# A change to a kernel

A Trainium2 kernel in raw Bass. Each change is traced through the code before it is run; then its result is given, and at the end why.

## The inputs

From the reference program:

~~~python
D_MODEL = 1024
BATCH = 1
SEQ = 256
DEPTH = 2
CTX_LEN = 256
GRID_W = 64
GLA_HEADS = 4
GLA_DK = 64
GLA_DV = 128
GLA_KW = GLA_HEADS * GLA_DK
GLA_VW = GLA_HEADS * GLA_DV
DECAY_RANK = 16
GATE_NORMALIZER = 16.0
CHUNK = 64
CONV_CH = D_MODEL - GLA_VW
CONV_K = 3
MIX_W = GLA_VW + CONV_CH
PROJ_SIZES = (GLA_KW, GLA_KW, GLA_VW, GLA_VW, DECAY_RANK, DECAY_RANK, CONV_CH, CONV_CH, CONV_CH)
PROJ_W = sum(PROJ_SIZES)
D_FF = 2816
N_EXPERTS = 8
TOP_K = 2
D_FF_EXPERT = 3584
N_DENSE = (DEPTH + 1) // 2
N_MOE = DEPTH // 2
EPS = 1e-6
kernel_name = "hybrid_gla_shortconv_moe_dit"
_drawn_inputs = setup_inputs
def setup_inputs(seed: int = 0) -> dict:
    key = jax.random.key(seed)
    ks = iter(jax.random.split(key, 32))
    nrm = lambda shape, scale: jax.random.normal(next(ks), shape, jnp.float32) * scale
    gain = lambda shape: 1.0 + nrm(shape, 0.02)
    d = D_MODEL
    return {
        "x": nrm((BATCH, SEQ, d), 1.0),
        "c": nrm((BATCH, d), 1.0),
        "ctx": nrm((BATCH, CTX_LEN, d), 1.0),
        "c_ctx": nrm((d,), 1.0),
        "w_mod": nrm((DEPTH, d, 6 * d), d ** -0.5),
        "b_mod": nrm((DEPTH, 6 * d), 0.02),
        "g_mix_pre": gain((DEPTH, d)),
        "g_mix_post": gain((DEPTH, d)),
        "w_in": nrm((DEPTH, d, PROJ_W), d ** -0.5),
        "w_decay": nrm((DEPTH, 2, DECAY_RANK, GLA_KW), DECAY_RANK ** -0.5),
        "b_decay": nrm((DEPTH, 2, GLA_KW), 0.5),
        "gla_norm": gain((DEPTH, GLA_DV)),
        "conv_w": nrm((DEPTH, CONV_K, CONV_CH), CONV_K ** -0.5),
        "w_out": nrm((DEPTH, MIX_W, d), MIX_W ** -0.5),
        "g_ffn_pre": gain((DEPTH, d)),
        "g_ffn_post": gain((DEPTH, d)),
        "w1": nrm((N_DENSE, d, D_FF), d ** -0.5),
        "w3": nrm((N_DENSE, d, D_FF), d ** -0.5),
        "w2": nrm((N_DENSE, D_FF, d), D_FF ** -0.5),
        "w_router": nrm((N_MOE, d, N_EXPERTS), d ** -0.5),
        "e_w1": nrm((N_MOE, N_EXPERTS, d, D_FF_EXPERT), d ** -0.5),
        "e_w3": nrm((N_MOE, N_EXPERTS, d, D_FF_EXPERT), d ** -0.5),
        "e_w2": nrm((N_MOE, N_EXPERTS, D_FF_EXPERT, d), D_FF_EXPERT ** -0.5),
    }
def setup_inputs(seed=0):
    import zlib
    import numpy as np
    out = dict(_drawn_inputs(seed))
    spreads = {}
    factors = {'gla_norm': 4.047}
    for name, (base, spread) in spreads.items():
        noise = np.random.default_rng([zlib.crc32(name.encode()), seed]).standard_normal(out[name].shape)
        drawn = base * np.exp(spread * noise) if base else spread * noise
        out[name] = __import__('jax').numpy.asarray(drawn.astype(out[name].dtype))
    for name, factor in factors.items():
        out[name] = (out[name] * factor).astype(out[name].dtype)
    return out
~~~

## The kernel

This version passes the check below. Parts that the changes do not touch are left out, as marked.

~~~python
# ... lines 1 to 5 stand in the diff
F32 = mybir.dt.float32
BF16 = mybir.dt.bfloat16
F32R = mybir.dt.float32r
I32 = mybir.dt.int32
# ... lines 10 to 15 stand in the diff
D = 1024
KD = D // P
CTX, SEQ = 256, 256
TOK = CTX + SEQ
TT = SEQ // P
DEPTH = 2
HEADS, DK, DV = 4, 64, 128
# ... lines 23 to 35 left out
COL = {"qk": 0, "v": 512, "g": 1024, "a": 1536, "B": 1568, "C": 2080, "h": 2592}
BM, GMP, GMO, GFP, GFO, BD, GN, CW, CC, CX = 0, 48, 56, 64, 72, 80, 84, 85, 97, 105
VROWS = 113
MODS = {"start": ((0, 0), (0, 1), (0, 2), (0, 3)), "keys": ((0, 4), (0, 5)), "added": ((0, 6), (0, 7)),
# ... lines 40 to 42 left out
SLOTS = 4
# ... lines 44 to 46 left out
ROWS_AT = HIGH_AT + 3 * KD * P
RINGW = ROWS_AT + 1024
UNITS = 2 * JF
PAIRS = KD // 2
IN_UNITS = []
# ... lines 52 to 162 left out
def plan():
    uses = []
    turn = [0]
    def use(name, bank, *chunks):
        uses.append((name, bank, chunks))
    def rot():
        turn[0] += 1
        return (turn[0] - 1) % 4
    def mods(place, banks=None):
        at = [0]
        def nxt():
            at[0] += 1
            return rot() if banks is None else banks[(at[0] - 1) % len(banks)]
        chunks = MODS[place]
        for n, ch in enumerate(chunks):
            use(("mrow", *ch), nxt(), ("mod", *ch))
            if n:
                use(("mcol", *chunks[n - 1]), nxt())
        use(("mcol", *chunks[-1]), nxt())
# ... lines 182 to 195 stand in the diff
            use(("ssq", 2 * L), 4)
            mods("entry1", (6, 7))
        for m in range(RT):
            use(("q", L, m), rot(), ("qk", L))
        for m in range(RT):
            use(("k", L, m), rot(), ("qk", L))
        use(("a", L), rot(), ("a", L))
        for i in range(4):
            use(("z", L, i), rot())
        if L == 0:
            use(("vec", 1), 7)
        for g in range(NG):
            use(("v", L, g), rot(), ("v", L))
        for b in blocks:
            use(("P", L, 0, b), 4 + b)
        for s in range(len(LEVELS)):
            if s < 2:
                use(("g", L, 2 * s), rot(), ("g", L))
                use(("g", L, 2 * s + 1), rot(), ("g", L))
            else:
                for w in "ChB":
                    use((w, L, s - 2), rot(), (w, L))
            for b in blocks:
                use(("P", L, s + 1, b), 4 + b)
        mods("keys1" if L else "keys", (turn[0] % 4, (turn[0] + 1) % 4))
        for i in range(4):
            use(("kt", L, i), 4 + i)
# ... lines 223 to 245 left out
        use(("ssq", 2 * L + 1), 5)
        if L == 0:
            mods("entry", (6, 7))
            for j in range(JF):
                use(("ffg", j), rot(), ("ff", j // 2))
                use(("ffu", j), rot(), ("ff", j // 2))
            for half in range(2):
                for m in range(4):
                    use(("y2", 4 * half + m), 4 + m if half == 0 else rot(), *[("w2", half, i) for i in range(3)])
            use(("yss", 1), 4)
            mods("second", (5, 6, 7))
    for i in range(2):
        use(("gate", i), (4, 7)[i])
    use(("lg",), 6)
    for i in range(4):
        use(("ht", i), rot())
    use(("pos",), 7)
    for i in range(4):
        use(("out", i), (0, 1, 4, 5)[i])
    return uses
def hybrid_backbone(nc, x, c, ctx_in, c_ctx, w_mod, b_mod, g_mix_pre, g_mix_post, w_in, w_decay, b_decay, gla_norm,
# ... lines 267 to 269 left out
    chunk_order, chunk_last = [], {}
    count = [0] * 8
    for n, (name, bank, chunks) in enumerate(uses):
        tile_at[name], bank_of[name], nth_of[name] = n, bank, count[bank]
        count[bank] += 1
        for ch in chunks:
# ... lines 276 to 281 stand in the diff
    chunk_order.insert(chunk_order.index(("mod", *MODS["residual"][0])), ("ff", 0))
    for half in range(2):
        for i in range(2):
            chunk_last["w2", half, i] = tile_at["y2", 4 * half] - 3 + i
    slot_sum = [0] * SLOTS
    chunk_value, slot_of, chunk_before = {}, {}, {}
    last_chunk = [None] * SLOTS
# ... lines 289 to 295 stand in the diff
        def sb(name, shape, dt=F32):
            return stack.enter_context(nc.sbuf_tensor(name, shape, dt))
        def sem(name):
            return stack.enter_context(nc.semaphore(name))
# ... lines 300 to 304 left out
        xT = sb("xT", [P, KD, TOK])
# ... lines 306 to 318 left out
        vecs = sb("vecs", [P, DEPTH, VROWS])
        modv = sb("modv", [P, DEPTH, 6, KD, 2])
# ... lines 321 to 343 left out
        mrow = ring[:, ROWS_AT:ROWS_AT + 512]
# ... lines 345 to 377 left out
        before = part(6400, P)
# ... lines 379 to 392 left out
        vrow = part(13824, DEPTH, P)
# ... lines 394 to 404 left out
        def slot(name, of=ring):
            i = slot_of[name]
            return of[:, i * CHUNKW:(i + 1) * CHUNKW]
        tile_ready = sem("tile_ready")
        mod_order = [name[1:] for name, _, _ in uses if name[0] == "mrow"]
# ... lines 410 to 415 stand in the diff
        vrow_clear = sem("vrow_clear")
        iota_done = sem("iota_done")
        consts_done = sem("consts_done")
        csil_ready = sem("csil_ready")
# ... lines 420 to 423 left out
        mod_ready = sem("mod_ready")
# ... lines 425 to 444 left out
        vstep = sem("vector_step")
# ... lines 446 to 509 left out
        def wait_tile(eng, name):
            eng.wait_ge(tile_ready, tile_at[name] + 1)
        def wait_drained(eng, name):
            eng.wait_ge(drained[bank_of[name]], nth_of[name] + 1)
        def drains(ins, name):
            ins.then_inc(drained[bank_of[name]], 1)
        def bank(name):
            return ps[bank_of[name]]
# ... lines 518 to 525 left out
        def in_chunk(u):
            kind, L, i = IN_UNITS[u]
            return ("wo", L, i // 4) if kind == "y" else (kind, L)
        def in_words(u, of=ring):
            kind, L, i = IN_UNITS[u]
# ... lines 531 to 538 left out
        def wait_used(eng, u):
            kind, L, i = IN_UNITS[u]
# ... lines 541 to 546 left out
            else:
                wait_tile(eng, (kind, L, i))
# ... lines 549 to 592 left out
        def rows(w, a, n):
            return w[:, a:a + n].rearrange("(k p) n -> p k n", p=P)
# ... lines 595 to 603 left out
        def _(sp):
            for t in range(NG):
                src = ctx_in[0] if t < 2 else x[0]
                sp.dma_start(xrow[:, t, :], src[(t % 2) * P:(t % 2 + 1) * P, :]).then_inc(rows_in, 16)
            for ch in chunk_order:
                before_ = chunk_before[ch]
                if before_ is not None and before_[0] == "w2" and before_[2] < 2:
                    sp.wait_ge(w2_used, before_[1] * (JF - 1) + 8 * (before_[2] + 1))
                elif before_ is not None:
                    sp.wait_ge(tile_ready, chunk_last[before_] + 1)
                kind = ch[0]
# ... lines 615 to 621 stand in the diff
                elif kind in COL:
                    sp.dma_start(d3, rows(w_in[ch[1]], COL[kind], 512)).then_inc(full, 16)
                elif kind == "wo":
                    sp.dma_start(d3, rows(w_out[ch[1]], 512 * ch[2], 512)).then_inc(full, 16)
                elif kind == "ff":
                    d4 = dst.rearrange("p (w k n) -> p w k n", w=2, k=KD)
                    sp.dma_start(d4[:, 0], rows(w1[0], 256 * ch[1], 256)).then_inc(full, 16)
                    sp.dma_start(d4[:, 1], rows(w3[0], 256 * ch[1], 256)).then_inc(full, 16)
                else:
                    k0 = 8 * ch[2]
                    nk = min(8, JF - k0)
                    src = rows(w2[0][k0 * P:(k0 + nk) * P], 512 * ch[1], 512)
                    sp.dma_start(d3[:, 0:nk], src).then_inc(full, 16)
            for e in range(NE):
                expert = slice(0, 1)
                if e:
                    sp.wait_ge(order_ready, 1)
                    expert = bass.ds(sp.value_load(queue_i[0:1, 1, e:e + 1], min_val=0, max_val=NE - 1), 1)
                for key in ORDER:
                    s, turn_ = piece(e, key)
                    if turn_ == 0 and s < 2 * SLOTS:
                        sp.wait_ge(tile_ready, chunk_last[last_chunk[s // 2]] + 1)
                    elif turn_ == 0:
                        wait_tile(sp, ("mcol", 1, 11) if s == ESLOTS - 3 else ("y", 1, KD - 1))
                    else:
                        wait_free(sp, e * PER + PLACE[key] - ESLOTS)
                    dst = piece_words(e, key)
                    kind, n, i = key
                    if kind == "gu":
# ... lines 651 to 654 left out
                        sp.dma_start(dst.rearrange("p (k n) -> p k n", k=tiles), src).then_inc(piece_in[s], 16)
                    else:
                        r0 = n * BLK + i * 2 * P
                        src = e_w2[0, expert, r0:r0 + 2 * P, :].rearrange("e (p k) n -> p (e k n)", k=2)
                        sp.dma_start(dst, src).then_inc(piece_in[s], 16)
            for i in range(4):
                wait_drained(sp, ("out", i))
                sp.dma_start(out[0, (i // 2) * P:(i // 2 + 1) * P, (i % 2) * 512:(i % 2 + 1) * 512],
                             osb[:, i // 2, (i % 2) * 512:(i % 2 + 1) * 512]).then_inc(stored, 16)
            sp.wait_ge(stored, 64)
        @block.gpsimd
        def _(pool):
# ... lines 667 to 671 left out
            wait_drained(pool, ("y", DEPTH - 1, 0))
# ... lines 673 to 677 left out
        def _(pe):
            at = [0]
            def begin(name, ahead=0):
                assert tile_at[name] == at[0] + ahead, name
                if nth_of[name]:
                    pe.wait_ge(drained[bank_of[name]], nth_of[name])
                return bank(name)
# ... lines 685 to 687 left out
            def weights(ch, **dims):
                pe.wait_ge(chunk_in[slot_of[ch]], chunk_value[ch])
# ... lines 690 to 694 left out
            def add_square(name, k, tiles, n):
                if k == 0 and nth_of[name]:
                    pe.wait_ge(drained[bank_of[name]], nth_of[name])
                pe.wait_ge(sq_ready, nsq[0] + 1)
                ins = pe.matmul(bank(name)[:, 0:n], ones[:], sq[:, nsq[0] % 2, 0:n],
                                start=(k == 0), stop=(k == tiles - 1))
                if k < tiles - 1:
                    ins.then_inc(sq_used, 1)
                else:
                    assert tile_at[name] == at[0], name
                    end(ins)
                nsq[0] += 1
            def last_square(name, n):
                acc = begin(name)
                pe.wait_ge(sq_used, squares_used[name] + KD - 1)
                pe.matmul(acc[:, 0:n], ones[:], tmp[:, 0, 0:n], start=True, stop=False)
                nsq[0] += KD
                pe.wait_ge(sq_ready, nsq[0])
                end(pe.matmul(acc[:, 0:n], ones[:], sq[:, (nsq[0] - 1) % 2, 0:n], start=False, stop=True))
# ... lines 714 to 723 left out
            def mod_rows(layer, i):
                acc = begin(("mrow", layer, i))
                w = weights(("mod", layer, i))
                for kk in range(2):
                    for g in range(4):
                        k = 4 * kk + g
                        ins = pe.matmul(acc[32 * g:32 * g + 32, :], csil[:, k, :], w[:, k, :],
                                        start=(kk == 0), stop=(kk == 1), skip_group_check=True)
                end(ins)
            def mod_cols(layer, i):
                acc = begin(("mcol", layer, i))
                wait_drained(pe, ("mrow", layer, i))
                for m in range(4):
                    ins = pe.transpose(acc[:, m * P:(m + 1) * P], mrow[:, m * P:(m + 1) * P], ident[:])
                end(ins)
# ... lines 739 to 749 left out
            def project_in(name, unit, c0):
                acc = begin(name)
                high, low = in_unit(unit)
# ... lines 753 to 771 left out
            def vectors(L):
                pe.wait_ge(consts_in[L], 16 * 10)
                acc = begin(("vec", L))
# ... lines 775 to 777 left out
            pe.wait_ge(rows_in, 16 * NG)
            for k in range(KD):
                acc = begin(("xt", k))
                for t in range(NG):
# ... lines 782 to 795 stand in the diff
                n = TOK - c0
                groups = range(c0 // P, NG)
                if L:
# ... lines 799 to 806 stand in the diff
                              low[:, k % 2, i * P:(i + 1) * P]) for i, job in enumerate(jobs)]
                    ins = row_products(2 * L * KD + k, tiles, in_high[:, k, :], x_low[:, k, :], k == 0, k == KD - 1)
                    if k % 2 and k < KD - 1:
                        ins.then_inc(pair_used, 1)
                acc = begin(("a", L))
# ... lines 812 to 821 left out
                pe.wait_ge(wdec_in, 16 * 4 * DEPTH)
                for i in range(4):
                    acc = begin(("z", L, i))
# ... lines 825 to 828 left out
                accs = []
                for k in range(KD):
                    if k % 2 == 0:
                        high, low = in_unit(("v", L, k // 2))
                    for g in range(NG):
                        if k == 0:
                            accs.append(begin(("v", L, g), g))
# ... lines 836 to 842 left out
                def scores(s, key, query):
                    for pair in range(c0 // (2 * P), 2):
                        accs = [begin(("P", L, s, 2 * pair + odd), odd) for odd in range(2)]
# ... lines 846 to 898 left out
                for pairs in ((0,), (1,)) if L == 0 else ((0, 1),):
                    heads = [2 * r + p for r in pairs for p in range(2)]
                    accs = {h: begin(("o", L, h), 2 * L + i) for i, h in enumerate(heads)}
# ... lines 902 to 938 left out
                accs = []
# ... lines 940 to 949 left out
                if L == 0:
                    mods("entry")
                    first = range(3)
                    accs = [begin(unit_tile(u), u) for u in first]
# ... lines 954 to 965 left out
                    for half in range(2):
                        accs = []
# ... lines 968 to 1318 left out
        def _(act):
# ... lines 1320 to 1339 left out
            def step(ins):
                steps[0] += 1
                ins.then_inc(astep, 1)
                return steps[0]
            def square(src, n):
                i = n_sq[0]
                if i >= 2:
                    act.wait_ge(*sq_free[i - 2])
                act.activation(sq[:, i % 2, 0:n], src, ACT.Square).then_inc(sq_ready, 1)
                n_sq[0] += 1
            def inverse_rms(name, n, width):
                wait_tile(act, name)
                i = n_rs[0]
                if i >= 2:
                    act.wait_ge(*rs_free[i - 2])
                r = rs[:, i % 2, 0:n]
                drains(act.activation(r, bank(name)[:, 0:n], ACT.Ln, scale=1.0 / width, bias=eps[:]), name)
                wait_drained(act, name)
# ... lines 1358 to 1370 stand in the diff
                            ins = act.activation(high[:, k, cols], hT[:, k, cols], ACT.Identity,
                                                 scale=scale[:, k, w:w + 1], bias=shift[:, k, w:w + 1])
                        ins.then_inc(high_row, 1)
                    for w, cols in halves:
                        ins = act.activation(hT[:, k, cols], hT[:, k, cols], ACT.Identity,
                                             scale=scale[:, k, w:w + 1], bias=shift[:, k, w:w + 1])
                    ins.then_inc(h_ready, 1)
            def output_high(m):
                u = IN_AT_UNIT["y", 1, m]
                ch = in_chunk(u)
                act.wait_ge(chunk_in[slot_of[ch]], chunk_value[ch])
                wait_used(act, u - 3)
                act.copy(in_high_words(u), in_words(u)).then_inc(y1_high, 1)
            def gated(name, m, layer, s, c0):
                gate = modv[:, layer, s, m]
                src = bank(name)
                if c0 == 0:
                    act.activation(hT[:, m, 0:CTX], src[:, 0:CTX], ACT.Identity, scale=gate[:, 0:1])
                drains(act.activation(hT[:, m, CTX:], src[:, CTX - c0:TOK - c0], ACT.Identity, scale=gate[:, 1:2]), name)
# ... lines 1390 to 1419 stand in the diff
                v = vecs[:, L, :]
                if L:
                    for k in range(KD):
                        act.wait_ge(res_ready, (2 * L - 1) * KD + k + 1)
                        square(xT[:, k, :], TOK)
                    inverse_rms(("ssq", 2 * L), TOK, D)
                    take_rows(*MODS["entry1"])
                modulate(2 * L, L, 0, 0, in_high)
                if L == 0:
                    for layer in range(DEPTH):
                        load_decay(layer)
                    load_vectors(1)
                for m in range(RT):
                    wait_tile(act, ("q", L, m))
                    drains(act.mul(qT[:, m, c0:], bank(("q", L, m))[:, 0:n], DK ** -0.5), ("q", L, m))
                for m in range(RT):
                    wait_tile(act, ("k", L, m))
                    drains(act.copy(kT[:, m, :], bank(("k", L, m))[:]), ("k", L, m))
                for i in range(4):
                    wait_tile(act, ("z", L, i))
                    drains(act.activation(la[:, i // 2, i % 2, :], bank(("z", L, i))[:], ACT.Identity,
                                          bias=v[:, BD + i:BD + i + 1]), ("z", L, i))
# ... lines 1442 to 1450 left out
                act.activation(lvl[:, 0], lvl[:, 0], ACT.Ln, bias=one[:]).then_inc(lnz_ready, 1)
                for g in range(NG):
                    wait_tile(act, ("v", L, g))
                    drains(act.copy(vtok[:, g, :], bank(("v", L, g))[:]), ("v", L, g))
                for s in range(len(LEVELS)):
# ... lines 1456 to 1459 left out
                    if s < 2:
                        for m in (2 * s, 2 * s + 1):
                            wait_tile(act, ("g", L, m))
                            drains(act.copy(mixT[:, m, c0:], bank(("g", L, m))[:, 0:n]), ("g", L, m))
                    else:
# ... lines 1465 to 1467 left out
                        drains(act.copy(tmp[:, 0, 0:n], bank(("C", L, s - 2))[:, 0:n]), ("C", L, s - 2))
# ... lines 1469 to 1471 left out
                wait_tile(act, ("P", L, len(LEVELS), 3))
# ... lines 1473 to 1480 left out
                for i in range(4):
                    wait_tile(act, ("kt", L, i))
                    g0 = 2 * (i % 2)
                    drains(act.copy(kdt[:, i // 2, g0:g0 + 2, :],
# ... lines 1485 to 1523 left out
                if L == 0:
                    for j in range(JF):
# ... lines 1526 to 1528 left out
                        drains(act.activation(tmp[:, j % 2, :], bank(("ffg", j))[:], ACT.Silu), ("ffg", j))
# ... lines 1530 to 1539 left out
            for i in range(2):
                wait_tile(act, ("gate", i))
                drains(act.copy(gate_rows[:, 4 * i:4 * i + 4, :],
# ... lines 1543 to 1545 left out
            for i in range(4):
                wait_tile(act, ("ht", i))
                drains(act.copy(htok[:, i // 2, (i % 2) * 512:(i % 2 + 1) * 512], bank(("ht", i))[:]), ("ht", i))
            act.wait_ge(route_ready, 1)
            def take_gather(e, to):
                act.wait_ge(gather_ready, 2 * e + 2)
                act.copy(to[:, 4:8, :], ps[5][:].rearrange("p (m t) -> p m t", m=4)).then_inc(xsel_scalar, 1)
            def few(e):
# ... lines 1554 to 1556 left out
                for blocks in SPANS:
# ... lines 1558 to 1564 left out
                    for b in blocks:
                        act.wait_ge(turn_ready, e * STEPS + 2 * b + 2)
                        act.copy(eh[:, b % 2, 0:256], ps[6 + b % 2][:, 0:256]).then_inc(eh_ready, 2)
            def few_end(e):
                act.wait_ge(y_ready, STEPS * (e + 1))
                act.copy(yslot[0:FEW, 0:512], ps[0][0:FEW, :]).then_inc(y_scalar, STEPS)
            def mid(e):
                narrow_next = act.mark_branch_hint_location()
                def split(n):
                    if n < PER:
# ... lines 1575 to 1579 left out
                        act.copy(highs[at_ % HIGHS], piece_words(e, ORDER[n])).then_inc(high_ready, 1)
# ... lines 1581 to 1587 left out
                def turned(b):
                    act.wait_ge(turn_ready, e * STEPS + 2 * b + 2)
                    act.copy(eh_high[:, b % 2, :], ps[6 + b % 2][:]).then_inc(eh_ready, 2)
# ... lines 1591 to 1602 left out
                act.copy(yslot[:, 0:512], ps[0][:]).then_inc(y_scalar, STEPS)
                return narrow_next
            def big(e):
                act.sem_inc(high_ready, PER)
                take_gather(e, xsel)
                for blocks in SPANS:
# ... lines 1609 to 1614 left out
                    for t in range(2):
                        for b in blocks:
                            act.wait_ge(turn_ready, e * STEPS + big_step(b, t) + 1)
                            act.copy(big_eh[:, 2 * t + b % 2, :], ps[6 + b % 2][:]).then_inc(eh_ready, 1)
# ... lines 1619 to 1621 left out
            def rest():
# ... lines 1623 to 1628 left out
                act.activation(token_sums[:, 4:6], token_sums[:, 4:6], ACT.Ln, scale=1.0 / D,
                               bias=eps[:]).then_inc(token_ln, 1)
# ... lines 1631 to 1634 left out
        def _(dve):
            steps = [0]
            n_rs = [0]
            def step(ins):
                steps[0] += 1
                ins.then_inc(vstep, 1)
                return steps[0]
            def wait_step(n=None):
                dve.wait_ge(vstep, steps[0] if n is None else n)
# ... lines 1644 to 1653 left out
            for s, half in enumerate(LEVELS):
# ... lines 1655 to 1661 left out
            step(dve.tensor_scalar(band, iota_r, -0.5, None, ALU.is_gt))
            for edge in range(RANK, P, RANK):
                wait_step()
                step(dve.scalar_tensor_tensor(out=band, in0=iota_r, scalar=edge - 0.5, in1=band, op0=ALU.is_gt,
                                              op1=ALU.subtract))
# ... lines 1667 to 1675 stand in the diff
                return dve.tensor_tensor(dst, src, high, ALU.subtract)
            def split_unit(u):
                ch = ("ff", u // 4)
                dve.wait_ge(chunk_in[slot_of[ch]], chunk_value[ch])
                if 3 <= u < 6:
                    wait_tile(dve, ("y", 0, KD - 1))
                elif u >= 6:
# ... lines 1683 to 1686 left out
            def split_step(d):
                half, k = d // JF, d % JF
                ch = ("w2", half, k // 8)
                w = slot(ch).rearrange("p (k n) -> p k n", k=KD)[:, k % 8, :]
                w_low = slot(ch, ring_r).rearrange("p (k n) -> p k n", k=KD)[:, k % 8, :]
                if d in (2, 3):
                    wait_tile(dve, unit_tile(UNITS - 1))
                dve.wait_ge(chunk_in[slot_of[ch]], chunk_value[ch])
# ... lines 1695 to 1699 left out
                dve.wait_ge(vstep, steps[0] - 1)
                low_part(ff_low[d % 4], ffh[:, k, :], ff_high[d % 4].bitcast(F32)).then_inc(w2_split, 1)
                wait_step()
                low_part(w_low, w, w2_high[d % 4].bitcast(F32)).then_inc(w2_split, 1)
            def split_in(*units):
# ... lines 1705 to 1711 stand in the diff
                    wait_step()
                    low_part(in_words(u, ring_r), in_words(u), in_high_words(u).bitcast(F32)).then_inc(in_split, 1)
            def output_low(*tiles):
                for m in tiles:
# ... lines 1716 to 1722 left out
            def low_row(norm, k, low, high):
                dve.wait_ge(h_ready, KD * norm + k + 1)
                low_part(low[:, k, :], hT[:, k, :], high[:, k, :].bitcast(F32)).then_inc(x_split, 1)
            def divide(dst, src, r):
                dve.tensor_tensor(dst, src, r, ALU.mult).then_inc(scaled, 1)
# ... lines 1728 to 1731 left out
            def normalise(norm, c0, split=None, between=()):
                r = inverse(TOK - c0)
                for k in range(KD):
                    divide(hT[:, k, c0:], xT[:, k, c0:], r)
                    if split and k >= 2:
                        low_row(norm, k - 2, *split)
                    if k == 5:
                        split_in(*between)
# ... lines 1740 to 1742 left out
            def add_branch(post, names, c0):
# ... lines 1744 to 1748 left out
                for k in range(KD):
# ... lines 1750 to 1752 left out
                    dve.tensor_tensor(xT[:, k, c0:], xT[:, k, c0:], hT[:, k, c0:], ALU.add).then_inc(res_ready, 1)
            def add_one_square(name, k, n):
                acc = tmp[:, 0, 0:n]
                i = first_square[name] + k
                dve.wait_ge(sq_ready, i + 1)
                if k == 0:
                    ins = dve.tensor_copy(acc, sq[:, i % 2, 0:n])
                else:
                    dve.wait_ge(sq_used, squares_used[name] + k)
                    ins = dve.tensor_tensor(acc, acc, sq[:, i % 2, 0:n], ALU.add)
                ins.then_inc(sq_used, 1)
            def add_squares(name, n, between):
                for k in range(KD - 1):
                    add_one_square(name, k, n)
                    between(k)
            def take_mods(*chunks):
                for layer, i in chunks:
                    name = ("mcol", layer, i)
                    s, k0 = i // 2, 4 * (i % 2)
                    wait_drained(dve, ("vec", layer))
                    wait_tile(dve, name)
                    part_ = bank(name)[:].rearrange("p (m g j) -> p m j g", m=4, g=4)[:, :, 0:2, :]
                    dst = modv[:, layer, s, k0:k0 + 4, :]
                    drains(dve.tensor_reduce(dst, part_, AX_X, ALU.add), name)
                    wait_drained(dve, name)
                    bias = vecs[:, layer, BM + 4 * i:BM + 4 * i + 4].unsqueeze(2).broadcast_to([P, 4, 2])
                    gain = {1: GMP, 2: GMO, 4: GFP, 5: GFO}.get(s)
                    ins = dve.tensor_tensor(dst, dst, bias, ALU.add)
                    if gain is None:
                        ins.then_inc(mod_ready, 1)
                    else:
                        step(ins)
                        wait_step()
                        g = vecs[:, layer, gain + k0:gain + k0 + 4].unsqueeze(2).broadcast_to([P, 4, 2])
# ... lines 1787 to 1805 stand in the diff
                n = TOK - c0
                v = vecs[:, L, :]
                if L:
                    normalise(2 * L, 0, (x_low, in_high), (("qk", 1, 3),))
                    split_in(("v", 1, 0), ("v", 1, 1))
                    take_mods(*MODS["entry1"])
                wait_tile(dve, ("a", L))
                acc = bank(("a", L))
                step(dve.tensor_scalar(a2[:, 0, :], acc[:], rank_rows[:, 0:1], None, ALU.mult))
                drains(dve.tensor_scalar(a2[:, 1, :], acc[:], rank_rows[:, 1:2], None, ALU.mult), ("a", L))
                wait_step()
                split_in(("v", L, 2), ("v", L, 3))
# ... lines 1818 to 1823 left out
                for r in range(RT):
                    step(dve.tensor_tensor_scan(cum[:, 0, r, :], first0[:], la[:, 0, r, :], 0.0, ALU.mult, ALU.add))
                    step(dve.tensor_tensor_scan(cum[:, 1, r, ::-1], last0[:, ::-1], la[:, 1, r, ::-1], 0.0,
                                                ALU.mult, ALU.add))
# ... lines 1828 to 1838 left out
                        wait_tile(dve, ("P", L, s - 1, 3))
# ... lines 1840 to 1844 left out
                def take_scores(s):
                    for b in range(c0 // P, 4):
# ... lines 1847 to 1849 left out
                        if s == 0:
                            same = ident[:].unsqueeze(1).broadcast_to([P, 4, P])
                            drains(dve.scalar_tensor_tensor(out=att[:, b], in0=acc, scalar=2.0, in1=same,
                                                            op0=ALU.mult, op1=ALU.mult), name)
                        else:
                            wait_drained(dve, ("P", L, s - 1, b))
                            mask = masks[:, s - 1, :].unsqueeze(1).broadcast_to([P, 4, P])
                            drains(dve.copy_predicated(att[:, b], mask, acc), name)
                def conv(i):
# ... lines 1859 to 1862 left out
                    drains(dve.tensor_tensor(u, tmp[:, 0, 0:n], bank(dve_h)[:, 0:n], ALU.mult), dve_h)
                    wait_drained(dve, dve_h)
                    y = mixT[:, HEADS + i, c0:]
                    dve.tensor_scalar(y, u, v[:, CW + 4 + i:CW + 5 + i], None, ALU.mult).then_inc(conv_read, 1)
# ... lines 1867 to 1882 left out
                    drains(dve.tensor_tensor(y, y, bank(dve_b)[:, 0:n], ALU.mult), dve_b)
# ... lines 1884 to 1889 left out
                for s in range(len(LEVELS)):
# ... lines 1891 to 1894 left out
                    for side, t in ((0, qT), (1, kT)):
                        dve.wait_ge(decay_ready, 2 * (len(LEVELS) * L + s) + side + 1)
                        buf = lvl[:, s % 2, side, :, c0:]
                        dve.tensor_tensor(buf, buf, t[:, :, c0:], ALU.mult).then_inc(level_ready, 1)
# ... lines 1899 to 1902 left out
                wait_tile(dve, ("P", L, len(LEVELS) - 1, 3))
# ... lines 1904 to 1908 left out
                for d in range(2):
                    dve.wait_ge(state_exp, 6 * L + d + 1)
                    dve.tensor_tensor(lvl[:, 0, d], lvl[:, 0, d], kT, ALU.mult).then_inc(state_ops, 1)
                take_scores(len(LEVELS))
                for d in range(2):
                    dve.wait_ge(state_exp, 6 * L + d + 3)
                    dve.tensor_tensor(lvl[:, 1, d, :, c0:], lvl[:, 1, d, :, c0:], qT[:, :, c0:],
                                      ALU.mult).then_inc(state_ops, 1)
# ... lines 1917 to 1921 left out
                for d in range(2):
                    order = list(range(NCH)) if d == 0 else list(range(3, -1, -1)) + list(range(NCH - 1, 3, -1))
                    seen = set()
                    for at_, ch in enumerate(order):
# ... lines 1926 to 1933 left out
                        for r in range(RT):
                            add = acc[:, (2 * j + r) * DV:(2 * j + r + 1) * DV]
# ... lines 1936 to 1946 left out
                            if closes and r == RT - 1:
                                drains(ins, name)
# ... lines 1949 to 1958 left out
                def head(h):
# ... lines 1960 to 1964 left out
                    drains(dve.tensor_tensor(t, r, bank(name)[:, 0:n], ALU.mult), name)
                    wait_drained(dve, name)
                    dve.wait_ge(gate_ready, HEADS * L + h + 1)
                    dve.scalar_tensor_tensor(out=mixT[:, h, c0:], in0=t, scalar=v[:, GN:GN + 1], in1=mixT[:, h, c0:],
                                             op0=ALU.mult, op1=ALU.mult).then_inc(mix_ready, 1)
# ... lines 1970 to 1976 left out
                if L == 0:
                    split_in(("y", L, 0), ("y", L, 1))
                head(2)
                if L == 0:
                    split_in(("y", L, 2))
                head(3)
                if L == 0:
                    take_mods(*MODS["outputs"])
                def units_between(k):
                    if k + 3 < KD:
                        if L:
                            output_low(k + 3)
                        else:
                            split_in(("y", L, k + 3))
                    if L == 0 and k == KD - 3:
                        for u in range(3):
                            split_unit(u)
                add_squares(("yss", 2 * L), n, units_between)
                add_branch(2 * L, lambda k: ("y", L, k), c0)
                take_mods(*MODS["residual" if L == 0 else "last"])
                if L:
                    dve.wait_ge(mod_ready, 12 * DEPTH)
                    for k in range(KD):
                        ins = dve.tensor_scalar(gate_diag[:, k, :], ident[:], modv[:, 1, 5, k, 1:2], None, ALU.mult)
                    ins.then_inc(gate_diag_ready, 1)
                normalise(2 * L + 1, c0, None if L else (x_low, x_high))
                if L == 0:
                    take_mods(*MODS["entry"])
                    for j in range(JF):
# ... lines 2006 to 2013 left out
                        drains(dve.tensor_tensor(ffh[:, j, :], tmp[:, j % 2, :], bank(("ffu", j))[:], ALU.mult),
                               ("ffu", j))
                    for d in range(2, 2 * JF):
                        split_step(d)
                        if d in range(JF + 5, JF + 13, 2):
                            add_one_square(("yss", 1), (d - JF - 5) // 2, TOK)
                    wait_step_used(dve, 2 * JF - 3)
                    split_in(("qk", 1, 0), ("qk", 1, 1), ("qk", 1, 2))
                    add_branch(1, lambda k: ("y2", k), 0)
                    take_mods(*MODS["second"])
# ... lines 2024 to 2030 left out
            drains(dve.tensor_copy(lg, bank(("lg",))[:, 0:TT * NE].rearrange("p (t e) -> p t e", t=TT)), ("lg",))
# ... lines 2032 to 2070 left out
            drains(dve.tensor_copy(cnt_i[:], acc[:, 2 * NE:3 * NE]), ("pos",))
# ... lines 2072 to 2077 left out
            def select(e):
                if e >= 2:
                    dve.wait_ge(sum_done, 4 * (e - 1))
                for t in range(TT):
# ... lines 2082 to 2085 left out
                    dve.tensor_scalar(selw[:, e % 2, t, :], slotno, one_hot, part_of,
                                      ALU.is_equal, ALU.mult).then_inc(sel_ready, 1)
# ... lines 2088 to 2136 left out
            def add_slots(e, banks=NEAR_SUMS):
                for i, (t, half) in enumerate(SUMS):
# ... lines 2139 to 2141 left out
                    dve.tensor_tensor(y, y, acc[:], ALU.add).then_inc(sum_done, 1)
            def few(e):
# ... lines 2144 to 2150 left out
                for b in range(NB):
# ... lines 2152 to 2154 left out
                    for q in range(2):
                        cols = slice(q * 256, (q + 1) * 256)
                        dve.tensor_tensor(hid[H * q:H * q + H, b % 2, 0:256], esg[H:2 * H, b % 2, cols],
                                          narrow_bank(b)[H:2 * H, cols], ALU.mult).then_inc(hid_ready, 1)
# ... lines 2159 to 2168 left out
            def mid(e):
# ... lines 2170 to 2177 left out
                def gate(b):
# ... lines 2179 to 2182 left out
                    dve.tensor_tensor(hid[:, b % 2, :], esg[:, b % 2, :], up_bank(b)[:],
                                      ALU.mult).then_inc(hid_ready, 2)
# ... lines 2185 to 2210 left out
            def big(e):
# ... lines 2212 to 2220 left out
                def add(s):
# ... lines 2222 to 2235 left out
                for s, blocks in enumerate(SPANS):
                    for t in range(2):
                        for b in blocks:
# ... lines 2239 to 2242 left out
                            dve.tensor_tensor(big_hid[:, 2 * t + b % 2, :], esg[:, b % 2, :], up[:],
                                              ALU.mult).then_inc(hid_ready, 1)
# ... lines 2245 to 2257 left out
            def rest():
                def gate_row(i):
                    cols = slice((i % 2) * 512, (i % 2 + 1) * 512)
                    dve.wait_ge(sum_done, 4 * (NE - 1) + SUMS.index((i // 2, i % 2)) + 1)
                    dve.tensor_tensor(osb[:, i // 2, cols].rearrange("p (k n) -> p k n", k=4),
                                      yacc[:, i // 2, cols].rearrange("p (k n) -> p k n", k=4),
                                      gate_rows[:, 4 * (i % 2):4 * (i % 2) + 4, :], ALU.mult).then_inc(y_gated, 1)
# ... lines 2265 to 2268 left out
                dve.tensor_reduce(token_sums[:, 4:6], sums_, AX_X, ALU.add).then_inc(token_sum_ready, 1)
# ... lines 2270 to 2272 left out
                for i in range(4):
# ... lines 2274 to 2276 left out
                    drains(dve.scalar_tensor_tensor(out=osb[:, i // 2, cols], in0=osb[:, i // 2, cols],
# ... lines 2278 to 2296 left out
~~~

## The check

Each version is built for the chip and then run in the instruction-level simulator with its race detector on. The run must end, and the outputs must be finite and agree with the reference within bounds. A version can fail by a data race, a semaphore race, a deadlock, NaN or inf, wrong values, a read of memory that it has not written, or a refusal by the build. The simulator fills memory that was never written with NaN and refuses most reads of bytes that still belong to an earlier tile.

## Change 1, to the kernel above

~~~diff
--- before.py
+++ after.py
@@ -1,5 +1,4 @@
 from contextlib import ExitStack
-from itertools import islice
 import numpy as np
 import concourse.bass as bass
 from concourse import mybir
@@ -10,6 +9,7 @@
 U8 = mybir.dt.uint8
 ALU = mybir.AluOpType
 ACT = mybir.ActivationFunctionType
+SILU = "silu_and_others"
 LOG_AND_EXP = "natural_log_exp_and_others"
 AX_X = mybir.AxisListType.X
 P = 128
@@ -182,14 +182,11 @@
     use(("vec", 0), 6)
     for k in range(KD):
         use(("xt", k), rot())
-    start = MODS["start"]
-    for n, ch in enumerate(start):
-        use(("mrow", *ch), rot(), ("mod", *ch))
-        if n:
-            use(("mcol", *start[n - 1]), rot())
-        if n == 2:
+    for q, ch in enumerate(MODS["start"]):
+        use(("mrow", *ch), 5, ("mod", *ch))
+        use(("mcol", *ch), 6 + q % 2)
+        if q == 0:
             use(("ssq", 0), 4)
-    use(("mcol", *start[-1]), rot())
     for L in range(DEPTH):
         blocks = range(4) if L == 0 else range(2, 4)
         if L:
@@ -276,6 +273,8 @@
             if ch not in chunk_last:
                 chunk_order.append(ch)
             chunk_last[ch] = n
+    chunk_order.remove(("qk", 0))
+    chunk_order.insert(1, ("qk", 0))
     chunk_order.remove(("ff", 0))
     chunk_order.remove(("qk", 1))
     chunk_order.insert(chunk_order.index(("mod", *MODS["second"][0])), ("qk", 1))
@@ -289,7 +288,7 @@
     for ch in chunk_order:
         i = min(range(SLOTS), key=lambda s: -1 if last_chunk[s] is None else chunk_last[last_chunk[s]])
         slot_of[ch], chunk_before[ch], last_chunk[i] = i, last_chunk[i], ch
-        slot_sum[i] += 32 if ch[0] == "ff" else 16
+        slot_sum[i] += 32 if ch[0] == "ff" or ch[0] == "mod" and ch[1:] in MODS["start"] else 16
         chunk_value[ch] = slot_sum[i]
     sums = [(name, 1 if name[0] == "oss" else KD) for name, _, _ in uses if name[0] in ("ssq", "oss", "yss")]
     with ExitStack() as stack:
@@ -410,6 +409,7 @@
         drained = [sem(f"bank{i}_drained") for i in range(8)]
         chunk_in = [sem(f"chunk_in{i}") for i in range(SLOTS)]
         rows_in = sem("rows_in")
+        pair_in = [sem(f"pair_in{p}") for p in range(PAIRS - 1)]
         consts_in = [sem(f"consts_in{i}") for i in range(DEPTH)]
         router_in = sem("router_in")
         wdec_in = sem("wdec_in")
@@ -615,7 +615,17 @@
                 dst = slot(ch)
                 full = chunk_in[slot_of[ch]]
                 d3 = dst.rearrange("p (k n) -> p k n", k=KD)
-                if kind == "mod":
+                if ch == ("qk", 0):
+                    continue
+                elif kind == "mod" and ch[1:] in MODS["start"]:
+                    p = ch[2]
+                    for half in range(2):
+                        sp.dma_start(d3[:, :, 256 * half:256 * (half + 1)],
+                                     rows(w_mod[0], D * half + 256 * p, 256)).then_inc(full, 16)
+                    qk = slot(("qk", 0)).rearrange("p (k n) -> p k n", k=KD)[:, 2 * p:2 * p + 2]
+                    qk_in = pair_in[p] if p < PAIRS - 1 else chunk_in[slot_of["qk", 0]]
+                    sp.dma_start(qk, rows(w_in[0][2 * p * P:(2 * p + 2) * P], COL["qk"], 512)).then_inc(qk_in, 16)
+                elif kind == "mod":
                     sp.dma_start(d3, rows(w_mod[ch[1]], 512 * ch[2], 512)).then_inc(full, 16)
                 elif kind == "a":
                     sp.dma_start(d3[:, :, 0:2 * RANK], rows(w_in[ch[1]], COL["a"], 2 * RANK)).then_inc(full, 16)
@@ -782,14 +792,9 @@
                     ins = pe.transpose(acc[:, t * P:(t + 1) * P], xrow[:, t, k * P:(k + 1) * P], ident[:])
                 end(ins)
             pe.wait_ge(csil_ready, 2)
-            start = MODS["start"]
-            for n, ch in enumerate(start):
-                mod_rows(*ch)
-                if n:
-                    mod_cols(*start[n - 1])
-                for k in range(3 * n, min(3 * n + 3, KD)):
-                    add_square(("ssq", 0), k, KD, TOK)
-            mod_cols(*start[-1])
+            mod_rows(*MODS["start"][0])
+            mod_cols(*MODS["start"][0])
+            last_square(("ssq", 0), TOK)
             pe.wait_ge(router_in, 16)
             for L in range(DEPTH):
                 c0 = first_col(L)
@@ -799,8 +804,15 @@
                     square_sum(("ssq", 2 * L), KD, TOK)
                     mods("entry1")
                 jobs = [("q", L, m, c0) for m in range(RT)] + [("k", L, m, 0) for m in range(RT)]
-                accs = [begin(job[0:3], i) for i, job in enumerate(jobs)]
+                late = MODS["start"][1:] if L == 0 else ()
+                if late:
+                    mod_rows(*late[0])
+                accs = [begin(job[0:3], i + (2 * len(late) - 1 if late else 0)) for i, job in enumerate(jobs)]
                 for k in range(KD):
+                    if late and k in (1, 3, 5):
+                        mod_cols(*late[k // 2])
+                    elif late and k in (2, 4):
+                        mod_rows(*late[k // 2])
                     if k % 2 == 0:
                         high, low = in_unit(("qk", L, k // 2))
                     tiles = [(accs[i][:, 0:TOK - job[3]], job[3], high[:, k % 2, i * P:(i + 1) * P],
@@ -1358,13 +1370,17 @@
                 act.activation(r, r, ACT.Exp, scale=-0.5).then_inc(rs_ready, 1)
                 n_rs[0] += 1
             def wait_mods(layer, s):
-                act.wait_ge(mod_ready, 12 * layer + 2 * s + 2)
+                act.wait_ge(mod_ready, len(MODS["start"]) + 12 * layer + 2 * s + 2)
             def modulate(norm, layer, s, c0, high=None):
                 scale, shift = modv[:, layer, s + 1], modv[:, layer, s]
                 halves = [(1, slice(CTX, TOK))] if c0 else [(0, slice(0, CTX)), (1, slice(CTX, TOK))]
                 for k in range(KD):
-                    if k in (0, 4):
-                        act.wait_ge(mod_ready, 12 * layer + 2 * s + 3 + k // 4)
+                    if norm == 0 and k % 2 == 0:
+                        if k:
+                            take_rows(MODS["start"][k // 2])
+                        act.wait_ge(mod_ready, k + 2)
+                    elif norm and k in (0, 4):
+                        act.wait_ge(mod_ready, len(MODS["start"]) + 12 * layer + 2 * s + 3 + k // 4)
                     act.wait_ge(scaled, 2 * KD * norm + k + 1)
                     if high is not None:
                         for w, cols in halves:
@@ -1390,30 +1406,27 @@
             def take_vectors(L):
                 wait_tile(act, ("vec", L))
                 drains(act.copy(vecs[:, L, :], bank(("vec", L))[:, 0:VROWS]), ("vec", L))
+            act.preload_act_table_set(SILU)
             take_vectors(0)
             wait_drained(act, ("vec", 0))
             act.wait_ge(consts_done, 1)
             act.activation(csil[:, :, 0], vecs[:, 0, CC:CC + 8], ACT.Silu).then_inc(csil_ready, 1)
             act.activation(csil[:, :, 1], vecs[:, 0, CX:CX + 8], ACT.Silu).then_inc(csil_ready, 1)
-            act.preload_act_table_set(LOG_AND_EXP)
             def take_rows(*chunks):
                 for layer, i in chunks:
                     wait_tile(act, ("mrow", layer, i))
                     if (layer, i) != (0, 0):
                         wait_tile(act, ("mcol", *mod_order[mod_order.index((layer, i)) - 1]))
                     drains(act.copy(mrow, bank(("mrow", layer, i))[:]), ("mrow", layer, i))
-            start_squares = iter(range(KD))
-            def start_square(n):
-                for k in islice(start_squares, n):
-                    wait_drained(act, ("xt", k))
-                    square(xT[:, k, :], TOK)
-            start_square(2)
-            for n, ch in enumerate(MODS["start"]):
-                take_rows(ch)
-                if n < 2:
-                    start_square(3)
-                elif n == 2:
-                    inverse_rms(("ssq", 0), TOK, D)
+            for k in range(KD):
+                if k % 2 == 0:
+                    wait_tile(act, ("xt", k + 1))
+                    drains(act.copy(xT[:, k + 1, :], bank(("xt", k + 1))[:]), ("xt", k + 1))
+                wait_drained(act, ("xt", k))
+                square(xT[:, k, :], TOK)
+            take_rows(MODS["start"][0])
+            act.preload_act_table_set(LOG_AND_EXP)
+            inverse_rms(("ssq", 0), TOK, D)
             for L in range(DEPTH):
                 c0 = first_col(L)
                 n = TOK - c0
@@ -1667,9 +1680,6 @@
             wait_step()
             step(dve.tensor_scalar(rank_rows[:, 0:1], band, -1.0, None, ALU.mult))
             step(dve.tensor_scalar(band, band, 1.0, None, ALU.add))
-            for k in range(KD):
-                wait_tile(dve, ("xt", k))
-                drains(dve.tensor_copy(xT[:, k, :], bank(("xt", k))[:]), ("xt", k))
             def high_part(dst, src):
                 return dve.tensor_copy(dst, src)
             def low_part(dst, src, high):
@@ -1705,7 +1715,10 @@
                 for unit in units:
                     u = IN_AT_UNIT[unit]
                     ch = in_chunk(u)
-                    dve.wait_ge(chunk_in[slot_of[ch]], chunk_value[ch])
+                    if unit[0:2] == ("qk", 0) and unit[2] < PAIRS - 1:
+                        dve.wait_ge(pair_in[unit[2]], 16)
+                    else:
+                        dve.wait_ge(chunk_in[slot_of[ch]], chunk_value[ch])
                     if u >= 3:
                         wait_used(dve, u - 3)
                     step(high_part(in_high_words(u), in_words(u)))
@@ -1787,19 +1800,46 @@
                         add = 1.0 if s in (1, 4) else 0.0
                         dve.scalar_tensor_tensor(out=dst, in0=dst, scalar=add, in1=g, op0=ALU.add,
                                                  op1=ALU.mult).then_inc(mod_ready, 1)
+            def take_pair(p):
+                name = ("mcol", 0, p)
+                wait_drained(dve, ("vec", 0))
+                wait_tile(dve, name)
+                part_ = bank(name)[:].rearrange("p (m g j) -> p m j g", m=4, g=4)[:, :, 0:2, :]
+                dst = [modv[:, 0, s, 2 * p:2 * p + 2, :] for s in range(2)]
+                step(dve.tensor_reduce(dst[1], part_[:, 2:4], AX_X, ALU.add))
+                drains(dve.tensor_reduce(dst[0], part_[:, 0:2], AX_X, ALU.add), name)
+                bias = [vecs[:, 0, BM + KD * s + 2 * p:BM + KD * s + 2 * p + 2].unsqueeze(2).broadcast_to([P, 2, 2])
+                        for s in range(2)]
+                wait_step()
+                step(dve.tensor_tensor(dst[1], dst[1], bias[1], ALU.add))
+                wait_drained(dve, name)
+                dve.tensor_tensor(dst[0], dst[0], bias[0], ALU.add).then_inc(mod_ready, 1)
+                wait_step()
+                g = vecs[:, 0, GMP + 2 * p:GMP + 2 * p + 2].unsqueeze(2).broadcast_to([P, 2, 2])
+                dve.scalar_tensor_tensor(out=dst[1], in0=dst[1], scalar=1.0, in1=g, op0=ALU.add,
+                                         op1=ALU.mult).then_inc(mod_ready, 1)
+            for k in range(0, KD, 2):
+                wait_tile(dve, ("xt", k))
+                drains(dve.tensor_copy(xT[:, k, :], bank(("xt", k))[:]), ("xt", k))
+                if k:
+                    add_one_square(("ssq", 0), k // 2 - 1, TOK)
+            for k in range(KD // 2 - 1, KD - 1):
+                add_one_square(("ssq", 0), k, TOK)
+            split_in(("qk", 0, 0))
+            take_pair(0)
             for k in range(KD):
                 wait_drained(dve, ("xt", k))
-            take_mods(*MODS["start"][0:2])
             r = inverse(TOK)
             for k in range(3):
                 divide(hT[:, k, :], xT[:, k, :], r)
-            take_mods(*MODS["start"][2:4])
             for p in range(PAIRS):
-                split_in(("qk", 0, p))
                 for k in (2 * p, 2 * p + 1):
                     low_row(0, k, x_low, in_high)
                     if k + 3 < KD:
                         divide(hT[:, k + 3, :], xT[:, k + 3, :], r)
+                if p < PAIRS - 1:
+                    take_pair(p + 1)
+                    split_in(("qk", 0, p + 1))
             split_in(("v", 0, 0), ("v", 0, 1))
             for L in range(DEPTH):
                 c0 = first_col(L)
~~~

### Trace

1. Hunks in order.
 - Imports: `islice` dropped, `SILU` added.
 - `plan()`: start tiles become `mrow` on bank 5, `mcol` on banks 6 and 7, `ssq` on bank 4.
 - `chunk_order`: `("qk", 0)` moves to index 1. `slot_sum`: 32 for start mods.
 - New semaphores `pair_in[0..2]`.
 - SP: each start mod chunk is two half DMAs plus a quarter of qk.
 - PE: one mod before layer 0, three inside the q/k loop; `last_square` for ssq 0.
 - ACT: `mod_ready` thresholds gain `len(MODS["start"])`; rows taken inside `modulate`; odd `xt` copies.
 - DVE: even `xt` copies, square adds, `split_in` on `pair_in`, `take_pair`.

2. Tile order. The plan gives vec0 (6), xt0..7 (0..3 twice), mrow0 (5), mcol0 (6), ssq0 (4), mrow1 (5), mcol1 (7), mrow2 (5), mcol2 (6), mrow3 (5), mcol3 (7), q0, q1, k0, k1 (0..3). On PE, after `mod_rows(*late[0])` the next tile is mcol1, with five tiles before q0; `2 * len(late) - 1` is 5. Then k=1 gives mcol1, k=2 mrow2, k=3 mcol2, k=4 mrow3, k=5 mcol3. The `begin` asserts hold. Eight `xt` turns leave rotation at 0, so q0 has bank 0 with `nth` 2.

3. Drains. Banks 0 and 2 hold even `xt`, drained by DVE; banks 1 and 3 hold odd `xt`, drained by ACT. Bank 6 goes vec0 (ACT), mcol0 (DVE), mcol2 (DVE); PE waits `drained[6]` at 1, then 2. No two engines increment one bank's semaphore concurrently, since PE's `begin` separates them.

4. Slots. The order is mod00, qk0, mod01, mod02, mod03. They take slots 0, 1, 2, 3, and mod03 replaces mod00 in slot 0 after `chunk_last[before_] + 1`, which is mrow0's tile. `chunk_in[0]` goes 32, then 64. Two halves add 16 each, and the weight wait asks for all 32. For qk, p=0..2 use separate semaphores, and p=3 gives `chunk_in[1]` 16, the only 16 counted for it. Could an intermediate value satisfy a wait? No: each wait is for a full total and mod03 is issued only after mrow0 consumed the first 32.

5. Contents. The halves read columns `256 * p` and `D + 256 * p`, so transposed blocks m=0,1 are shift for k=2p, 2p+1 and m=2,3 scale. `take_pair` sends `part_[:, 2:4]` to s=1 and `part_[:, 0:2]` to s=0. Bias row `BM + KD * s + 2 * p` equals the old `BM + 4 * i + m`. `GMP + 2 * p` and the 1.0 match s=1. Shapes are [P,2,2] throughout. The values agree.

6. Does the start of ACT and DVE deadlock? ACT square 2 waits for square 0 to be used; DVE adds square 0 after copying xt2, needing only `sq_ready` 1. ACT square 7 needs square 5 used, which DVE adds after sq_ready 6. `last_square` waits `sq_used` 7, matching DVE's seven increments, and `sq_ready` 8. The `sq_free` construction is left out; seven `sq_used` increments per sum are unchanged from the removed `add_square`. No cycle in what is printed.

7. Does the interleaved loop deadlock? First trip: DVE `take_pair(0)` gives `mod_ready` 2; ACT does k=0,1; DVE splits rows 0,1. PE runs products 0, then mcol1 waits mrow1's drain by ACT at k=2. ACT can reach it after k=1. DVE `take_pair(1)` then gets mcol1, giving `mod_ready` 4 for ACT k=2,3. Middle: PE k=2 issues mrow2, needs `split_in(("qk",0,1))`, which follows `take_pair(1)`; mcol2 at k=3 needs ACT's rows at k=4, after k=3. Scaled rows run ahead: divides 3 and 4 precede `take_pair(1)`. Last: mrow3 at PE k=4, ACT takes it at k=6, mcol3 at PE k=5, `take_pair(3)` after rows 4 and 5. `split_in` for p=3 needs unit 0 used, done at PE k=1. This proceeds.

8. Earlier `split_in(("qk",0,0))`: could its high words alias `xrow`? The layout is left out, but DVE has passed square 6, and ACT copied xt7 before square 6, so every transpose of `xrow` is over. Closed for that alias. `tmp[:, 0]` holds the square sum; ACT's later C copy comes after ssq0's tile.

9. `take_pair` waits. The s=1 reduce is a `step`, the s=0 reduce a drain; `wait_step()` precedes the s=1 bias add, `wait_drained(dve, name)` the s=0 add, a second `wait_step()` the gain. Each read of a fresh write is waited on.

10. The total of `mod_ready`. Before: 4 start chunks at one increment each, 12 per layer, 24 in all. Now four `take_pair` calls make two each: 8, so 28 in all. `wait_mods(0, 2)` asks 4+0+4+2 = 10, which is 8 plus chunks 4 and 5: right. `modulate` for later norms likewise gained 4. Which other line waits on this semaphore? Untouched DVE code for L=1:
 `take_mods(*MODS["residual" if L == 0 else "last"])`
 `dve.wait_ge(mod_ready, 12 * DEPTH)`
 followed by `gate_diag[:, k, :]` from `modv[:, 1, 5, k, 1:2]`.
 The threshold remains 24 where the total is 28.

11. What does 24 now cover? Layer 1 chunk i gives increment 17+i, given the in-order counting that ACT's waits assume, so 24 is chunk (1,7). `modv[:, 1, 5]` comes from chunks (1,10) and (1,11), increments 27 and 28. The member list of `MODS["last"]` is left out, but it is the last mods group in the code and (1,11) closes the order. For s=5 the final write is `scalar_tensor_tensor(...).then_inc(mod_ready, 1)`, with no wait after it inside `take_mods`. Chunk (1,10)'s write is followed by chunk (1,11)'s waits on later DVE work, but (1,11)'s gain write has only the stale wait behind it, already satisfied.

12. Is DVE program order enough for k=4..7? The four copies k=0..3 stand between. On Vector the Trainium skill's VectorE page says the pipeline drain does not make a same-engine read after write safe, and that a semaphore is wanted, though it measured one intervening op as removing the stale read. So the number on silicon might be right, but nothing orders the read of `modv[:, 1, 5, 4..7]` after its write by a semaphore. The kernel's other dependent DVE pairs carry `wait_step` or `wait_drained`, and this wait was exactly that guard when the total was 24.

13. Other open points: the `silu_and_others` name is not confirmed by the Trainium skill, and any remaining use of `islice` would be in left-out lines. Neither gives a printed failure.

14. Weighing. Banks, slots, chunk counts, modulation values and the interleaving close. The one printed fault is the `12 * DEPTH` wait that was not raised by four: `gate_diag` reads the last gate chunk with no ordering on its write. It holds on every schedule as a missing order, so the race detector should report a data race on `modv`, unless it credits same-engine order.

Verdict before the run: it fails with a data race (chance of passing: 17 in 100).

### Result

The version failed with a data race.

~~~text
RaceCondition: Single-core race (core 0)
READ(modv) without proper synchronization with prior op WRITE(modv) which is DVE instruction #936, but this READ is only synchronized with DVE instructions through #935.
Prior Instruction I-25594 : DVE TensorScalarPtr wait:S[vector_step]>=336 out=[dt.float32@modv_set+184:[[192, 128], [1, 8]]] in=[dt.float32@modv_set+184:[[192, 128], [1, 8]], 0, dt.float32@vecs_set+189:[[226, 128], [1, 4], [0, 2]]] op0=AluOpType.add reverse0=False op1=AluOpType.mult reverse1=False apply_transpose=False is_tensor_scalar_addr=False is_scalar_tensor_tensor=True is_tensor_tensor_scan=False negate_second_output=False  update:S[mod_ready]++1
Current Instruction I-25600 : DVE TensorScalarPtr out=[dt.float32@xT_set+2048:[[4096, 128], [1, 128]]] in=[dt.float32@ident_set:[[128, 128], [1, 128]], dt.float32@modv_set+185:[[192, 128], [1, 1]]] op0=AluOpType.mult reverse0=False op1=AluOpType.bypass reverse1=False apply_transpose=False is_tensor_scalar_addr=False is_scalar_tensor_tensor=False is_tensor_tensor_scan=False negate_second_output=False 
~~~

## Trying a fix

Steps 10 and 11 found it. I-25594 is the gain write of chunk (1,11), `modv_set+184`, that is `modv[:, 1, 5, 4..7]`; I-25600 is the `gate_diag` read at +185, k=4. The threshold 24 must become 28, so that the read waits for #936.

~~~diff
--- before.py
+++ after.py
@@ -2036,5 +2036,5 @@
                 take_mods(*MODS["residual" if L == 0 else "last"])
                 if L:
-                    dve.wait_ge(mod_ready, 12 * DEPTH)
+                    dve.wait_ge(mod_ready, len(MODS["start"]) + 12 * DEPTH)
                     for k in range(KD):
                         ins = dve.tensor_scalar(gate_diag[:, k, :], ident[:], modv[:, 1, 5, k, 1:2], None, ALU.mult)
~~~

`MODS["start"]` holds four chunks with two increments each and the other 20 chunks give one, so `mod_ready` reaches exactly 28, at the gain write of chunk (1,11). That write precedes the wait on DVE, so the wait cannot deadlock. The other printed thresholds already carry the four extra increments. What remains is a fault later in the run that this race hid, or a left-out wait on `mod_ready`; both look unlikely. Chance of passing: 90 in 100.

The patched version passed the check.

The run confirms that the raised threshold clears the check, and no second fault showed; the patched version was not run on a chip. The patch cures the fault for the check and gives up no part of the change. In the forecast, "The other printed thresholds already carry the four extra increments" is too wide: `modulate` waits for `k + 2` at norm 0, rightly, within the start chunks' own eight increments.

## Why change 1 failed

The rule comes from the message: the checker does not accept program order on the Vector engine, so a read needs a wait that covers the write, or an explicit drain between them. Before the change, 24 was the full count and protected these lines. On the chip, the Trainium skill's VectorE page measured that one intervening DVE op removes the stale read, and four `gate_diag` writes stand between here.

On a chip. Only the checker objects to this; by the code and the pages no harm to the result on a chip follows (not run).

The trace in hindsight. The forecast before the first run was right, by the true cause. Steps 10 and 11 decided it, and their counts hold.

Step 1 is false where it says "three inside the q/k loop"; `mod_rows(*late[0])` stands before that loop, which holds two `mod_rows` and three `mod_cols`. Step 2 used the right place. Step 1's line on ACT's `mod_ready` thresholds is too wide as well, since at norm 0 `modulate` waits for `k + 2`.

Step 11's membership of `MODS["last"]`, step 6's `sq_free` and step 12's "other dependent DVE pairs" rested on left-out lines. Step 12's sentence on those pairs is also too narrow: the printed `add_one_square` guards its running sum with a wait on `sq_used`, not with `wait_step` or `wait_drained`. The result settles step 14's doubt about same-engine order. The patched version builds with the `silu_and_others` name and without `islice`, which closes step 13.

To carry over. When a change makes some producers increment a counting semaphore more often, recompute every absolute threshold on it, including those in untouched code and those that guard a Vector instruction against an earlier one on the same engine.
